# A change to a kernel

A Trainium2 kernel in raw Bass. Each change is traced through the code before it is run; then its result is given, and at the end why.

## The inputs

From the reference program:

~~~python
D_MODEL = 1024
BATCH = 1
SEQ = 256
DEPTH = 1
DIFF_HEADS = D_MODEL // 256
DIFF_QK_DIM = 64
DIFF_V_DIM = 2 * DIFF_QK_DIM
DIFF_WIDTH = DIFF_HEADS * DIFF_V_DIM
MOBA_HEADS = D_MODEL // 128
MOBA_HEAD_DIM = 64
MOBA_WIDTH = MOBA_HEADS * MOBA_HEAD_DIM
MOBA_BLOCK = 256
MOBA_TOPK = 3
MIX_WIDTH = DIFF_WIDTH + MOBA_WIDTH
Q_BLOCK = 128
DIFF_QK_COLS = DIFF_HEADS * 2 * DIFF_QK_DIM
IN_COLS = 2 * DIFF_QK_COLS + DIFF_WIDTH + 3 * MOBA_WIDTH
REL_BUCKETS = 32
REL_MAX_DIST = 128
N_BIAS_COLS = 2 * DIFF_HEADS + MOBA_HEADS
PEER_HEADS = 8
PEER_NKEYS = 128
PEER_N_EXPERTS = PEER_NKEYS * PEER_NKEYS
PEER_KEY_DIM = 128
PEER_TOPK = 16
PEER_CHUNK = 128
NORM_EPS = 1e-6
NEG_INF = -1e30
kernel_name = 'hymba_diffattn_moba_peer_block'
_drawn_inputs = setup_inputs
def setup_inputs(seed: int = 0) -> dict:
    key = jax.random.key(seed)
    ks = jax.random.split(key, 18)
    D = D_MODEL
    f32 = jnp.float32
    nrm = lambda k, shape, s: jax.random.normal(k, shape, f32) * s
    return {
        'x': nrm(ks[0], (BATCH, SEQ, D), 1.0),
        'c': nrm(ks[1], (BATCH, D), 1.0),
        'rel_bias': nrm(ks[2], (REL_BUCKETS, N_BIAS_COLS), 0.5),
        'w_ada': nrm(ks[3], (DEPTH, D, 6 * D), D ** -0.5),
        'b_ada': nrm(ks[4], (DEPTH, 6 * D), 0.02),
        'norm1_g': 1.0 + nrm(ks[5], (DEPTH, D), 0.05),
        'w_in': nrm(ks[6], (DEPTH, D, IN_COLS), D ** -0.5),
        'diff_lambda': nrm(ks[7], (DEPTH, 4, DIFF_QK_DIM), 0.1),
        'diff_subln_g': 1.0 + nrm(ks[8], (DEPTH, DIFF_V_DIM), 0.05),
        'w_out': nrm(ks[9], (DEPTH, MIX_WIDTH, D), MIX_WIDTH ** -0.5),
        'norm2_g': 1.0 + nrm(ks[10], (DEPTH, D), 0.05),
        'peer_wq': nrm(ks[11], (DEPTH, D, PEER_HEADS * 2 * PEER_KEY_DIM), D ** -0.5),
        'peer_keys': nrm(ks[12], (DEPTH, PEER_HEADS, 2, PEER_NKEYS, PEER_KEY_DIM), PEER_KEY_DIM ** -0.5),
        'peer_u': nrm(ks[13], (DEPTH, PEER_N_EXPERTS, D), D ** -0.5),
        'peer_v': nrm(ks[14], (DEPTH, PEER_N_EXPERTS, D), PEER_HEADS ** -0.5),
        'final_g': 1.0 + nrm(ks[15], (D,), 0.05),
    }
def setup_inputs(seed=0):
    import zlib
    import numpy as np
    out = dict(_drawn_inputs(seed))
    spreads = {}
    factors = {}
    for name, (base, spread) in spreads.items():
        noise = np.random.default_rng([zlib.crc32(name.encode()), seed]).standard_normal(out[name].shape)
        drawn = base * np.exp(spread * noise) if base else spread * noise
        out[name] = __import__('jax').numpy.asarray(drawn.astype(out[name].dtype))
    for name, factor in factors.items():
        out[name] = (out[name] * factor).astype(out[name].dtype)
    return out
~~~

## The kernel

This version passes the check below. Parts that the changes do not touch are left out, as marked.

~~~python
from contextlib import ExitStack
import concourse.bass as bass
from concourse import mybir
P = 128
D = 1024
SEQ = 256
DC = D // P
TT = SEQ // P
DIFF_HEADS = 4
MOBA_HEADS = 8
DH = 64
GW = 256
MAPS = 2 * DIFF_HEADS + MOBA_HEADS
PAIRS = MAPS // 2
UNITS = TT * PAIRS
REL_BUCKETS = 32
HEADS = 8
TOPK = 16
HK = HEADS * TOPK
KEYS = 128
LISTS = 2 * HEADS
BLOCKS = 128
STREAM = 2 * BLOCKS
RAW = 5
# ... lines 25 to 31 stand in the diff
GATE_AT = 52
GT = 4
# ... lines 34 to 38 left out
EPS = 1e-6
MASKED = -1e30
LAMBDA_INIT = 0.8 - 0.6
QK_SCALE = DH ** -0.5
TABLE = P - 1 + SEQ
LOG_BUCKETS = [16, 19, 21, 24, 27, 31, 35, 40, 46, 52, 59, 67, 77, 87, 99, 113]
PIECE = DC * D
ALU = mybir.AluOpType
ACT = mybir.ActivationFunctionType
AX = mybir.AxisListType
# ... lines 49 to 56 left out
def hybrid_peer_layer(nc, x, c_col, c_row, rel_t, w_mod, w_gate, cols, b_row, lam, final_g,
                      w_in, w_out, wq, keys_t, u_t, v_b, out):
    base = (nc.sbuf_base + 31) // 32 * 32
    with ExitStack() as ctx:
        ctx.enter_context(nc.sbuf_tensor("arena", [P, 52900], F32))
        def at(name, word, shape, dt=F32):
            return nc.alloc_sbuf_tensor_at(name, shape, dt, offset=base + 4 * word)
        def sem(name):
            return ctx.enter_context(nc.semaphore(name))
        R = [0, PIECE, 2 * PIECE, 3 * PIECE, 4 * PIECE]
        RAW0, X0, M0, G20, S0 = 40960, 45056, 47104, 51200, 52224
        act = at("act", 0, [P, BLOCKS, SEQ])
# ... lines 69 to 83 stand in the diff
        probT = at("probT", R[1] + 6144, [P, 2, 4, P])
        g1b = at("g1b", R[1] + 7168, [P, D])
        qk = at("qk", R[3], [P, 2 * PAIRS, SEQ])
        nat = at("nat", R[3] + 4096, [P, TT, D])
        acc = at("acc", R[3] + 6144, [P, D])
        crow = at("crow", R[3] + 7168, [P, D])
# ... lines 90 to 99 left out
        part = at("part", R[2] + 1280, [P, 2, HEADS, TOPK])
# ... lines 101 to 107 left out
        h2r = at("h2r", R[4] + 4096, [P, 2, DC, SEQ], F32R)
# ... lines 109 to 111 left out
        acc_g2 = at("acc_g2", RAW0, [P, D])
# ... lines 113 to 117 left out
        diag = at("diag", RAW0 + 1536, [P, TT, P])
        hT = at("hT", RAW0 + 2048, [P, DC, SEQ])
        xs = at("xs", X0, [P, TT, D])
        bias = at("bias", M0, [P, MAPS, SEQ])
        diff_out = at("diff_out", M0, [P, TT, 512])
        head_junk = at("head_junk", M0 + 1024, [P, TT * DIFF_HEADS, P])
        keys = at("keys", M0 + 2048, [P, LISTS, KEYS])
# ... lines 125 to 134 left out
        ident = at("ident", S0, [P, P])
# ... lines 136 to 148 left out
        bcol = small_cols[:, 0:4 * DC].rearrange("p (n c) -> p n c", n=4)
# ... lines 150 to 152 left out
        a2 = sm("a2", [P, 2, DC])
        sq = sm("sq", [P, 3, TT])
        rstd = sm("rstd", [P, 3, TT])
        sq_cols = sm("sq_cols", [P, TT, D // GW])
# ... lines 157 to 168 left out
        banks = ctx.enter_context(nc.psum_tensor("banks", [P, 8, 512], F32))
        bank = [banks[:, n, :] for n in range(8)]
        scratch = nc.dram_tensor("bias_table", [MAPS, TABLE], F32, kind="Internal")
        c_in, small_in, lam_sem, rel_in, g1row_in, g2row_in, fin_in = map(
            sem, ("c_in", "small_in", "lam_sem", "rel_in", "g1row_in", "g2row_in", "fin_in"))
        x_in = [sem(f"x_in{t}") for t in range(TT)]
        shift_in = [sem(f"shift_in{c}") for c in range(DC)]
# ... lines 176 to 182 stand in the diff
        bias_in = [sem(f"bias_in{n}") for n in range(2)]
        const_ready, ones_ready, pool_step = map(sem, ("const_ready", "ones_ready", "pool_step"))
# ... lines 185 to 191 stand in the diff
        rstd_ready, xn_ready = map(sem, ("rstd_ready", "xn_ready"))
        xT_ready, hT_ready, h_high, h_split, proj_out = map(
            sem, ("xT_ready", "hT_ready", "h_high", "h_split", "proj_out"))
        group_high, group_low, out_low, query_low, group_done = map(
            sem, ("group_high", "group_low", "out_low", "query_low", "group_done"))
        scores_ready, logits_ready, max_ready, exp_done, attn_ready = map(
            sem, ("scores_ready", "logits_ready", "max_ready", "exp_done", "attn_ready"))
        pT_ready, pT_out, pv_done, pv_out, head_sq, nat_ready = map(
            sem, ("pT_ready", "pT_out", "pv_done", "pv_out", "head_sq", "nat_ready"))
        mixT_ready, mix_high, mix_split, x1_ready = map(sem, ("mixT_ready", "mix_high", "mix_split", "x1_ready"))
        x2T_ready, h2T_even, h2T_odd, h2_high, h2_split = map(
            sem, ("x2T_ready", "h2T_even", "h2T_odd", "h2_high", "h2_split"))
# ... lines 204 to 210 left out
        wh_ready, wl_ready, peer_ready, x2_ready, final_ready = map(
            sem, ("wh_ready", "wl_ready", "peer_ready", "x2_ready", "final_ready"))
        block = ctx.enter_context(nc.Block())
        GROUPS = [(n, col) for n in ("win0", "win1a", "win1b", "win2", "wo", "wq0", "wq1")
                  for col in range(0, wide_of[n], GW)]
# ... lines 216 to 247 stand in the diff
            return GT * min(max(n - GATE_AT, 0), NG)
# ... lines 249 to 255 left out
        def _(sp):
            def load(name, dst, src):
                sp.dma_start(dst[:, :, :], src).then_inc(loaded[name], 16)
# ... lines 259 to 284 left out
            sp.wait_ge(sc1_ready, DC)
            load("win1b", full["win1b"], w_in[1][:, :, D // 2:D])
            sp.wait_ge(table_out, 16)
# ... lines 288 to 313 stand in the diff
                    sp.wait_ge(block_used, n - RAW + 1)
                sp.dma_start(raw[n % RAW][:, :], u_t[n] if n < BLOCKS else v_b[n - BLOCKS]
                             ).then_inc(raw_full[n % RAW], 16)
            sp.wait_ge(wl_ready, BLOCKS)
# ... lines 318 to 324 left out
        def _(pool):
# ... lines 326 to 334 left out
            half = REL_BUCKETS // 2
            nc.gpsimd.tensor_copy(table[:, P - 1:P - 1 + half], rel[:, 0:half]).then_inc(table_built, 1)
            for n, lo in enumerate(LOG_BUCKETS):
                hi = (LOG_BUCKETS + [SEQ])[n + 1]
                nc.gpsimd.tensor_copy(table[:, P - 1 + lo:P - 1 + hi],
                                      rel[:, half + n:half + n + 1].broadcast_to([MAPS, hi - lo])
# ... lines 341 to 358 stand in the diff
                                            high_slot(w)[:, :, e * P:(e + 1) * P].bitcast(F32), ALU.subtract
                                            ).then_inc(group_low, 1)
# ... lines 361 to 365 left out
        def _(sc):
# ... lines 367 to 377 left out
            nc.scalar.activation(rstd[:, 0, :], sq[:, 0, :], ACT.Sqrt).then_inc(rooted, 1)
            sc.wait_ge(rstd_ready, 1)
            sc.wait_ge(squared, 1)
            nc.scalar.activation(nat[:, 0, :], xs[:, 0, :], ACT.Copy, scale=rstd[:, 0, 0:1]).then_inc(xn_ready, 1)
# ... lines 382 to 391 stand in the diff
                c = 2 * b
                sc.wait_ge(mod_ready, nth)
                n, col = place(c)
# ... lines 395 to 399 left out
                nc.scalar.activation(dst[:, 0, c:c + 2, :], hT[:, c:c + 2, :], ACT.Copy).then_inc(done, 1)
            def proj_copy(g):
                sc.wait_ge(group_done, g + 1)
                kind, n = GIVES[g]
                src = bank[whole_bank(g) if g < WHOLE else 4 - g % 2]
                if kind == "v":
                    if g == 2:
                        sc.wait_ge(lam_ready, 2)
                        sc.wait_ge(table_out, 16)
                    nc.scalar.activation(v[:, :, n:n + GW], src.rearrange("p (t n) -> p t n", t=TT), ACT.Copy
                                         ).then_inc(proj_out, 1)
                else:
                    n += PAIRS if kind == "k" else 0
                    nc.scalar.activation(qk[:, n:n + 2, :].rearrange("p a s -> p (a s)"), src, ACT.Copy,
                                         scale=QK_SCALE if kind == "q" else 1.0).then_inc(proj_out, 1)
            def exps(a):
                nk = (unit(a)[1] + 1) * P
                sc.wait_ge(max_ready, a + 1)
                if a >= 2:
                    sc.wait_ge(pT_ready, a - 1)
                for m in range(2):
                    nc.scalar.activation(prob[:, a % 2, m, 0:nk], logit[:, a % 2, m, 0:nk], ACT.Exp,
                                         bias=nmax[:, a, m:m + 1], accum_out=psum_[:, a, m:m + 1]
                                         ).then_inc(exp_done, 1)
            def pT_copy(a):
# ... lines 425 to 429 left out
                nc.scalar.activation(probT[:, a % 2, 0:n, :].rearrange("p n q -> p (n q)"),
                                     bank[pT_bank(a)][:, 0:n * P], ACT.Copy).then_inc(pT_out, 1)
            for c in range(DC):
                n, col = x_place(c)
                sc.wait_ge(mod_ready, c + 1)
# ... lines 435 to 464 stand in the diff
                    nc.scalar.activation(diff_out[:, :, :], banks[:, 6:8, :], ACT.Copy).then_inc(pv_out, 1)
                if a == UNITS - 2:
                    sc.wait_ge(var_ready, 2)
                    nc.scalar.activation(hrs[:, :], hsq[:, :], ACT.Sqrt).then_inc(rooted, 1)
# ... lines 469 to 559 left out
        def _(pe):
            def to_columns(src, done, chunks, place, scaled=False):
                for c in chunks:
                    for t in range(TT):
                        b, col = place(c)
                        dst, here = bank[b][:, col + t * P:col + (t + 1) * P], src[:, t, c * P:(c + 1) * P]
                        if scaled:
                            last = nc.tensor.matmul(dst, here, diag[:, t, :], start=True, stop=True)
                        else:
                            last = nc.tensor.transpose(dst, here, ident[:, :])
# ... lines 570 to 616 stand in the diff
                        if g == 0 and e == 0 and c % 2 == 0:
# ... lines 618 to 622 left out
                for e in range(2):
                    out, here = bank[4 + g][:, e * GW:(e + 1) * GW], slice(e * P, (e + 1) * P)
                    for c in range(DC):
# ... lines 626 to 654 stand in the diff
            for c in range(DC):
                if c in (2, 4):
# ... lines 657 to 673 stand in the diff
                moba, t, _ = unit(a)
                if moba:
# ... lines 676 to 687 stand in the diff
                        last = nc.tensor.transpose(bank[pT_bank(a)][:, n * P:(n + 1) * P],
                                                   prob[:, a % 2, m, kb * P:(kb + 1) * P], ident[:, :])
                last.then_inc(pT_ready, 1)
# ... lines 691 to 699 stand in the diff
                for m in range(1 + moba):
                    w, c0 = (DH, (2 * j + m) * DH) if moba else (P, j * P)
                    v0 = 512 * moba + c0
                    for kb in range(t + 1):
# ... lines 704 to 727 stand in the diff
            weigh(UNITS - 1)
# ... lines 729 to 736 left out
            to_columns(nat, x2T_ready, range(DC), place_h2)
# ... lines 738 to 746 stand in the diff
            pe.wait_ge(loaded["keys"], 16)
# ... lines 748 to 817 left out
            for n in range(BLOCKS):
                if n == TURN_AT:
                    pe.wait_ge(chosen_ready, 1)
                    for t in range(TT):
                        for k in range(3):
                            last = nc.tensor.transpose(bank[6 + t][:, k * P:(k + 1) * P], chosen[:, t, k, :],
                                                       ident[:, :])
                        last.then_inc(cT_ready, 1)
# ... lines 826 to 832 stand in the diff
        @block.vector
        def _(ve):
            steps = [0]
            ada_steps = [0]
            def link(ins):
                steps[0] += 1
                ins.then_inc(v_step, 1)
                ve.wait_ge(v_step, steps[0])
            def add_chunk(dst, w, c, done=None):
                if c == 0:
                    ins = nc.vector.tensor_scalar(dst[:, :], w[:, 0, :], cact[:, 0:1], None, ALU.mult)
                else:
                    ve.wait_ge(ada_step, ada_steps[0])
                    ins = nc.vector.scalar_tensor_tensor(out=dst[:, :], in0=w[:, c, :], scalar=cact[:, c:c + 1],
                                                         in1=dst[:, :], op0=ALU.mult, op1=ALU.add)
                if c < DC - 1:
                    ins.then_inc(ada_step, 1)
                    ada_steps[0] += 1
                else:
                    ins.then_inc(done, 1)
            def mod_chunk(w, a, kind, col, c):
# ... lines 854 to 880 stand in the diff
            def odd_chunk(a, b, nth, place, src_ready, odd):
                c = 2 * b + 1
                ve.wait_ge(mod_ready, nth)
                n, col = place(c)
# ... lines 885 to 887 left out
            def rest(dst, b, high, done):
                two = slice(2 * b, 2 * b + 2)
                ve.wait_ge(high, b + 1)
                nc.vector.tensor_tensor(dst[:, 1, two, :], hT[:, two, :], dst[:, 0, two, :].bitcast(F32),
                                        ALU.subtract).then_inc(done, 1)
# ... lines 893 to 916 left out
            for n in range(2):
                nc.vector.tensor_tensor_reduce(out=lam_t[:, n, :], in0=lam_in[:, 2 * n * DH:(2 * n + 1) * DH],
                                               in1=lam_in[:, (2 * n + 1) * DH:(2 * n + 2) * DH], scale=1.0,
                                               scalar=0.0, op0=ALU.mult, op1=ALU.add,
# ... lines 921 to 929 stand in the diff
            nc.vector.tensor_scalar(sub08[:, :], sub, 1.0 - LAMBDA_INIT, None, ALU.mult)
            def logits(a):
# ... lines 932 to 944 stand in the diff
                                        negate=True).then_inc(max_ready, 1)
            def combine(a):
                _, t, j = unit(a)
                nk = (t + 1) * P
                ve.wait_ge(exp_done, 2 * (a + 1))
                link(nc.vector.reciprocal(rsum[:, a, :], psum_[:, a, :]))
                link(nc.vector.tensor_scalar(rlam[:, a:a + 1], rsum[:, a, 1:2], neglam[:, 0:1], None, ALU.mult))
                link(nc.vector.tensor_scalar(prob[:, a % 2, 1, 0:nk], prob[:, a % 2, 1, 0:nk], rlam[:, a:a + 1],
                                             None, ALU.mult))
# ... lines 954 to 991 stand in the diff
                        nc.vector.tensor_tensor(nat[:, t, 0:512].rearrange("p (h d) -> p h d", d=P),
# ... lines 993 to 1015 left out
                                            ALU.subtract).then_inc(mix_split, 1)
# ... lines 1017 to 1023 stand in the diff
                cols = slice(g * GW, (g + 1) * GW)
                ve.wait_ge(group_done, WO + g + 1)
                link(nc.vector.tensor_tensor(nat[:, :, cols], bank[4 + g].rearrange("p (t n) -> p t n", t=TT),
                                             spread(g1b[:, cols], 1, TT), ALU.mult))
                nc.vector.tensor_tensor(xs[:, :, cols], xs[:, :, cols], nat[:, :, cols], ALU.add
# ... lines 1029 to 1045 stand in the diff
            nc.vector.tensor_scalar(sq[:, 1, :], sq[:, 1, :], 1.0 / D, EPS, ALU.mult, ALU.add).then_inc(var_ready, 1)
            ve.wait_ge(rooted, 3)
            nc.vector.reciprocal(rstd[:, 1, :], rstd[:, 1, :]).then_inc(rstd_ready, 1)
            ve.wait_ge(rstd_ready, 2)
            nc.vector.tensor_scalar(nat[:, 0, :], xs[:, 0, :], rstd[:, 1, 0:1], None, ALU.mult).then_inc(xn_ready, 1)
            for b in range(DC // 2):
                odd_chunk(a2, b, DC + 1, place_h2, x2T_ready, h2T_odd)
                if b:
                    rest(h2r, b - 1, h2_high, h2_split)
# ... lines 1055 to 1063 stand in the diff
                for k in range(0, TOPK, 8):
# ... lines 1065 to 1204 left out
    rows = {
        "x": np.asarray(x)[0],
        "c_col": column(np.asarray(c)[0]),
        "rel_t": np.ascontiguousarray(np.asarray(rel_bias)[:, maps].T),
        "c_row": np.ascontiguousarray(np.asarray(c).reshape(1, D)),
        "w_mod": np.ascontiguousarray(np.asarray(w_ada)[0].reshape(D, 6, DC, P).transpose(1, 3, 2, 0)[[0, 1, 3, 4]]),
# ... lines 1211 to 1230 left out
~~~

## The check

Each version is built for the chip and then run in the instruction-level simulator with its race detector on. The run must end, and the outputs must be finite and agree with the reference within bounds. A version can fail by a data race, a semaphore race, a deadlock, NaN or inf, wrong values, a read of memory that it has not written, or a refusal by the build. The simulator fills memory that was never written with NaN and refuses most reads of bytes that still belong to an earlier tile.

## Change 1, to the kernel above

~~~diff
--- before.py
+++ after.py
@@ -25,7 +25,7 @@
 HI = 3
 WS = 3
 WHOLE = 6
-LATE = 13
+LATE = 12
 EXP_AT = 38
 POOL_LOW = 46
 TURN_AT = 46
@@ -69,15 +69,15 @@
         sc1_w = at("sc1_w", R[0], [P, DC, D])
         sh1_w = at("sh1_w", R[2], [P, DC, D])
         g1_w = at("g1_w", R[4], [P, DC, D])
-        sc2_w = at("sc2_w", R[0], [P, DC, D])
-        sh2_w = at("sh2_w", R[2], [P, DC, D])
+        early = at("early", R[1], [P, DC // 2, D])
+        sc2_w = [at("sc2_w", R[0] + 4096, [P, DC // 2, D]), early]
+        sh2_w = [at("sh2_w", R[0], [P, DC // 2, D]), early]
         g2_w = at("g2_w", R[1], [P, DC, D])
         place = {"win0": R[4], "win1a": R[1] + 4096, "win1b": R[0], "win2": R[2], "wo": R[4], "wq0": R[0], "wq1": R[2]}
         wide_of = {n: D // 2 if n in ("win1a", "win1b") else D for n in place}
         full = {n: at(n, w, [P, DC, wide_of[n]]) for n, w in place.items()}
-        low_of = {n: at(n + "_low", w, [P, DC, wide_of[n]], F32R) for n, w in place.items()}
-        high_of = [at("high0", R[3] + 4096, [P, DC, GW], F32R), at("high1", RAW0 + 2048, [P, DC, GW], F32R),
-                   at("high2", R[3], [P, DC, GW], F32R), at("high3", R[3] + 2048, [P, DC, GW], F32R)]
+        low_of = {n: at(n + "_low", place[n], [P, DC, D], F32R) for n in ("wo", "wq0", "wq1")}
+        high_of = [at("high0", R[3], [P, DC, GW], F32R), at("high1", R[3] + 2048, [P, DC, GW], F32R)]
         hh = at("hh", R[1], [P, 2, DC, SEQ], F32R)
         logit = at("logit", R[1] + 4096, [P, 2, 2, SEQ])
         prob = at("prob", R[1] + 5120, [P, 2, 2, SEQ])
@@ -176,7 +176,7 @@
         scale_in = [sem(f"scale_in{c}") for c in range(DC)]
         win0_in = [sem(f"win0_in{c}") for c in range(DC)]
         win1a_in = [sem(f"win1a_in{c}") for c in range(DC)]
-        names = ("win1b", "win2", "g1", "sc2", "sh2", "wo", "wq0", "g2", "wq1", "keys")
+        names = ("win1b", "win2", "g1", "sc2a", "sc2b", "sh2a", "sh2b", "wo", "wq0", "g2", "wq1", "keys")
         loaded = {n: sem(f"loaded_{n}") for n in names}
         raw_full = [sem(f"raw_full{n}") for n in range(RAW)]
         table_built, table_out, out_done = map(sem, ("table_built", "table_out", "out_done"))
@@ -185,7 +185,7 @@
         cact_ready, squared, rooted, diag_ready, lam_exp, lam_ready = map(
             sem, ("cact_ready", "squared", "rooted", "diag_ready", "lam_exp", "lam_ready"))
         v_step = sem("v_step")
-        ada_step = sem("ada_step")
+        ada_step, sc2_read, sh2_read = map(sem, ("ada_step", "sc2_read", "sh2_read"))
         crow_in, crow_ready, sc1_ready, sh1_ready, mod_ready = map(
             sem, ("crow_in", "crow_ready", "sc1_ready", "sh1_ready", "mod_ready"))
         var_ready, acc_ready, rows_ready, rows_read = map(sem, ("var_ready", "acc_ready", "rows_ready", "rows_read"))
@@ -216,32 +216,26 @@
         N_IN, N_OUT = 12, 4
         WO, WQ = N_IN, N_IN + N_OUT
         GIVES = [(kind, n * (GW if kind == "v" else 2)) for n in range(4) for kind in "qkv"]
-        STEPS = [(g, e, third) for g in range(WHOLE, N_IN) for e in range(2) for third in range(3)]
-        FIRST = 3
-        FILL = [3, 2, 3, 2, 3, 2, 3, 3, 2, 3, 2, 3, 2]
+        STEPS = [(g, e, quarter) for g in range(WHOLE, N_IN) for e in range(2) for quarter in range(4)]
+        FIRST = 4
+        FILL = [4, 4, 3, 4, 4, 3, 4, 4, 3, 4, 4, 3]
         assert FIRST + sum(FILL) == len(STEPS) and len(FILL) == LATE
         def steps_at(a):
             return STEPS[FIRST + sum(FILL[:a]):FIRST + sum(FILL[:a + 1])]
         def done_at(a):
-            return [g for g, e, third in steps_at(a) if (e, third) == (1, 2)]
-        def early(g, a):
-            return (g, 1, 2) in steps_at(a)[:3]
+            return [g for g, e, quarter in steps_at(a) if (e, quarter) == (1, 3)]
         def high_slot(w):
-            return high_of[w % 2 if w < N_IN else 2 + w % 2]
-        ADA = ["g1", "sc2", "sh2", "g2"]
-        ada_w = {"g1": g1_w, "sc2": sc2_w, "sh2": sh2_w, "g2": g2_w}
+            return high_of[w % 2]
         def unit(a):
             return a // 8, a // 2 % TT, a // 4 % 2 * 2 + a % 2
-        def score_banks(a):
-            return (3, 4) if a > LATE and (a - LATE) % 2 else (0, 1)
+        def score_bank(a):
+            return a % 2
         def pT_bank(a):
-            return 5 if a > LATE and (a - LATE) % 2 else 2
+            return (2, 5)[a % 2]
         def whole_bank(g):
             return (0, 1, 2, 5, 6, 7)[g]
         def x_place(c):
             return 3 + c // 2 % 2, c % 2 * SEQ
-        def same_banks(a):
-            return a if a <= LATE else a - 1
         def s_bank(g):
             return (4, 5, 2, 3)[g % 4]
         def gated_before(n):
@@ -288,26 +282,28 @@
             load_bias(0)
             sp.wait_ge(sh1_ready, DC)
             load("win2", full["win2"], w_in[2])
+            load("sc2a", sc2_w[0], w_mod[3][:, 0:DC // 2, :])
+            load("sc2b", sc2_w[1], w_mod[3][:, DC // 2:DC, :])
             load_bias(1)
             sp.wait_ge(group_done, WHOLE)
+            load("g1", g1_w, w_gate[0])
             sp.dma_start(g1b[:, :], b_row[0:1, :].broadcast_to([P, D])).then_inc(g1row_in, 16)
             sp.dma_start(g2b[:, :], b_row[1:2, :].broadcast_to([P, D])).then_inc(g2row_in, 16)
-            load("g1", g1_w, w_gate[0])
             sp.wait_ge(group_done, 8)
-            load("sc2", sc2_w, w_mod[3])
+            load("sh2a", sh2_w[0], w_mod[2][:, 0:DC // 2, :])
+            sp.wait_ge(sc2_read, DC)
+            load("sh2b", sh2_w[1], w_mod[2][:, DC // 2:DC, :])
             sp.wait_ge(acc_ready, 1)
             load("wo", full["wo"], w_out)
             sp.wait_ge(group_done, N_IN)
-            load("sh2", sh2_w, w_mod[2])
-            sp.wait_ge(acc_ready, 2)
+            load("wq1", full["wq1"], wq[1])
+            sp.wait_ge(sh2_read, DC)
             load("wq0", full["wq0"], wq[0])
             sp.wait_ge(logits_ready, UNITS)
             load("keys", keys, keys_t)
-            sp.wait_ge(acc_ready, 3)
-            load("wq1", full["wq1"], wq[1])
             sp.wait_ge(x1_ready, N_OUT)
             load("g2", g2_w, w_gate[1])
-            sp.wait_ge(rows_ready, 3)
+            sp.wait_ge(rows_ready, 2)
             sp.wait_ge(h2_split, DC // 2)
             for n in range(STREAM):
                 if n >= RAW:
@@ -341,18 +337,13 @@
                                       ).then_inc(table_built, 1)
             pool.wait_ge(table_built, 2 + len(LOG_BUCKETS))
             pool.dma_start(scratch.ap(), table[:, :]).then_inc(table_out, 16)
-            for w, (name, col) in list(enumerate(GROUPS))[WHOLE:]:
-                if w == WO:
-                    pool.wait_ge(pv_out, 1)
-                    nc.gpsimd.tensor_tensor(head_junk[:, :, :].rearrange("p h d -> p (h d)"),
-                                            diff_out[:, :, :].rearrange("p t d -> p (t d)"),
-                                            diff_out[:, :, :].rearrange("p t d -> p (t d)"), ALU.mult
-                                            ).then_inc(head_sq, 1)
-                if WO <= w <= WQ:
-                    continue
-                if w == WQ + 1:
-                    pool.wait_ge(query_low, 2)
-                pool.wait_ge(group_high, w - WHOLE + 1)
+            pool.wait_ge(pv_out, 1)
+            nc.gpsimd.tensor_tensor(head_junk[:, :, :].rearrange("p h d -> p (h d)"),
+                                    diff_out[:, :, :].rearrange("p t d -> p (t d)"),
+                                    diff_out[:, :, :].rearrange("p t d -> p (t d)"), ALU.mult).then_inc(head_sq, 1)
+            pool.wait_ge(query_low, 2)
+            for w, (name, col) in list(enumerate(GROUPS))[WQ + 1:]:
+                pool.wait_ge(group_high, w - WO + 1)
                 for e in range(2):
                     c = slice(col + e * P, col + (e + 1) * P)
                     nc.gpsimd.tensor_tensor(low_of[name][:, :, c], full[name][:, :, c],
@@ -382,10 +373,7 @@
             def high_group(w):
                 name, col = GROUPS[w]
                 sc.wait_ge(loaded[name], 16)
-                if w == WHOLE + 1:
-                    sc.wait_ge(h_split, DC // 2)
-                if w > WHOLE:
-                    sc.wait_ge(group_done, w - 1)
+                sc.wait_ge(group_done, w - 1 if w >= WO + 2 else N_IN)
                 nc.scalar.activation(high_slot(w)[:, :, :], full[name][:, :, col:col + GW], ACT.Copy
                                      ).then_inc(group_high, 1)
             def high_columns(dst, a, b, nth, place, src_ready, even, odd, done):
@@ -435,30 +423,16 @@
                 sc.wait_ge(xT_ready, c // 2 * 2 + 2)
                 nc.scalar.activation(hT[:, c, :], bank[n][:, col:col + SEQ], ACT.Identity, scale=a1[:, 0, c:c + 1],
                                      bias=a1[:, 1, c:c + 1]).then_inc(hT_ready, 1)
-            for b in range(DC // 2):
-                sc.wait_ge(hT_ready, 2 * b + 2)
-                nc.scalar.activation(hh[:, 0, 2 * b:2 * b + 2, :], hT[:, 2 * b:2 * b + 2, :], ACT.Copy
-                                     ).then_inc(h_high, 1)
             sc.wait_ge(lam_ready, 2)
             nc.scalar.activation(lexp[:, :], lsum[:, :], ACT.Exp).then_inc(lam_exp, 1)
-            high_group(WHOLE)
             for g in range(WHOLE):
                 proj_copy(g)
-            high_group(WHOLE + 1)
+            exps(0)
             for a in range(UNITS):
-                if a < LATE:
-                    exps(a)
-                    for g in (done_at(a - 1) if a else []):
-                        if g + 2 < N_IN and not early(g, a - 1):
-                            high_group(g + 2)
-                    for g in done_at(a):
-                        proj_copy(g)
-                        if g + 2 < N_IN and early(g, a):
-                            high_group(g + 2)
-                elif a == LATE:
-                    exps(a)
-                if a >= LATE and a + 1 < UNITS:
+                if a + 1 < UNITS:
                     exps(a + 1)
+                for g in done_at(a) if a < LATE else []:
+                    proj_copy(g)
                 pT_copy(a)
                 if a == 8:
                     sc.wait_ge(pv_done, 8)
@@ -570,47 +544,31 @@
                     last.then_inc(done, 1)
             def mod_row(src, half, dst):
                 return nc.tensor.matmul(dst, ones[:, :], src[:, half * 512:half * 512 + 512], start=True, stop=True)
-            def group_step(w, x, dst, rows, e, third, x_split=None):
+            def query_group(w, dst, first):
                 name, col = GROUPS[w]
                 high, low = high_slot(w), low_of[name]
-                out = dst[:, e * 256:(e + 1) * 256]
-                here = slice(e * P, (e + 1) * P)
-                if third < 2:
-                    if e == 0 and third == 0:
-                        pe.wait_ge(group_high, w - WHOLE + 1)
-                    for c in range(third * DC // 2, (third + 1) * DC // 2):
-                        if x_split is not None and e == 0 and c % 2 == 0:
-                            pe.wait_ge(x_split, c // 2 + 1)
+                pe.wait_ge(group_high, w - WO + 1)
+                for e in range(2):
+                    out = dst[:, e * 256:(e + 1) * 256]
+                    for c in range(DC):
+                        if first and e == 0 and c % 2 == 0:
+                            pe.wait_ge(h2_split, c // 2 + 1)
                         for part in range(2):
-                            if rows:
-                                nc.tensor.matmul(out, x[:, part, c, here], high[:, c, :],
-                                                 start=(c == 0 and part == 0), stop=False)
-                            else:
-                                nc.tensor.matmul(out, high[:, c, here], x[:, part, c, :],
-                                                 start=(c == 0 and part == 0), stop=False)
-                    return
-                if w == WQ:
-                    pe.wait_ge(query_low, e + 1)
-                else:
-                    pe.wait_ge(group_low, 2 * (w - WHOLE - (5 if w > WQ else 0)) + (2 if rows else 1 + e))
-                for c in range(DC):
-                    if rows:
-                        last = nc.tensor.matmul(out, x[:, 0, c, here], low[:, c, col:col + GW],
+                            nc.tensor.matmul(out, high[:, c, e * P:(e + 1) * P], h2r[:, part, c, :],
+                                             start=(c == 0 and part == 0), stop=False)
+                    if w == WQ:
+                        pe.wait_ge(query_low, e + 1)
+                    else:
+                        pe.wait_ge(group_low, 2 * (w - WQ - 1) + 1 + e)
+                    for c in range(DC):
+                        last = nc.tensor.matmul(out, low[:, c, col + e * P:col + (e + 1) * P], h2r[:, 0, c, :],
                                                 start=False, stop=(c == DC - 1))
-                    else:
-                        last = nc.tensor.matmul(out, low[:, c, col + e * P:col + (e + 1) * P], x[:, 0, c, :],
-                                                start=False, stop=(c == DC - 1))
-                if e == 1:
-                    last.then_inc(group_done, 1)
-            def group(w, x, dst, rows, x_split=None):
-                for e in range(2):
-                    for third in range(3):
-                        group_step(w, x, dst, rows, e, third, x_split)
+                last.then_inc(group_done, 1)
             def out_group(g):
                 w = WO + g
                 name, col = GROUPS[w]
                 high, low = high_slot(w), low_of[name]
-                pe.wait_ge(group_high, w + 1 - WHOLE)
+                pe.wait_ge(group_high, g + 1)
                 for e in range(2):
                     out, here = bank[4 + g][:, e * GW:(e + 1) * GW], slice(e * P, (e + 1) * P)
                     for c in range(DC):
@@ -626,29 +584,34 @@
                         last = nc.tensor.matmul(out, hh[:, 0, c, here], low[:, c, col:col + GW],
                                                 start=False, stop=(c == DC - 1), skip_group_check=True)
                 last.then_inc(group_done, 1)
-            def proj_step(g, e, third):
-                if g >= WHOLE + 2 and (e, third) == (0, 0):
-                    pe.wait_ge(proj_out, g - 1)
-                group_step(g, hh, bank[4 - g % 2], GIVES[g][0] == "v", e, third, h_split if g == WHOLE else None)
+            def plain(g, e, chunks, dst, first, final):
+                name, col = GROUPS[g]
+                out = dst[:, e * 256:(e + 1) * 256]
+                for c in chunks:
+                    if GIVES[g][0] == "v":
+                        last = nc.tensor.matmul(out, hT[:, c, e * P:(e + 1) * P], full[name][:, c, col:col + GW],
+                                                start=(first and c == 0 and e == 0), stop=(c == DC - 1),
+                                                skip_group_check=True)
+                    else:
+                        last = nc.tensor.matmul(out, full[name][:, c, col + e * P:col + (e + 1) * P], hT[:, c, :],
+                                                start=(first and c == 0 and e == 0), stop=(c == DC - 1),
+                                                skip_group_check=True)
+                if final:
+                    last.then_inc(group_done, 1)
+            def proj_step(g, e, quarter):
+                if (e, quarter) == (0, 0):
+                    pe.wait_ge(loaded[GROUPS[g][0]], 16)
+                    if g >= WHOLE + 2:
+                        pe.wait_ge(proj_out, g - 1)
+                plain(g, e, range(2 * quarter, 2 * quarter + 2), bank[4 - g % 2], True, (e, quarter) == (1, 3))
             def whole_chunk(c):
                 pe.wait_ge(hT_ready, c + 1)
                 pe.wait_ge(win0_in[c], 16)
                 for g in range(WHOLE):
-                    name, col = GROUPS[g]
-                    if name == "win1a" and col == 0:
+                    if g == 4:
                         pe.wait_ge(win1a_in[c], 16)
                     for e in range(2):
-                        out = bank[whole_bank(g)][:, e * 256:(e + 1) * 256]
-                        if GIVES[g][0] == "v":
-                            last = nc.tensor.matmul(out, hT[:, c, e * P:(e + 1) * P], full[name][:, c, col:col + GW],
-                                                    start=(c == 0 and e == 0), stop=(c == DC - 1),
-                                                    skip_group_check=True)
-                        else:
-                            last = nc.tensor.matmul(out, full[name][:, c, col + e * P:col + (e + 1) * P], hT[:, c, :],
-                                                    start=(c == 0 and e == 0), stop=(c == DC - 1),
-                                                    skip_group_check=True)
-                    if c == DC - 1:
-                        last.then_inc(group_done, 1)
+                        plain(g, e, [c], bank[whole_bank(g)], True, e == 1 and c == DC - 1)
             pe.wait_ge(const_ready, 2)
             pe.wait_ge(xn_ready, TT)
             to_columns(nat, xT_ready, range(4), x_place)
@@ -657,17 +620,16 @@
                     pe.wait_ge(hT_ready, c)
                     to_columns(nat, xT_ready, range(c + 2, c + 4), x_place)
                 whole_chunk(c)
-            for step in STEPS[:FIRST]:
-                proj_step(*step)
             def scores(a):
                 moba, t, j = unit(a)
                 j += DIFF_HEADS * moba
                 nk = (t + 1) * P
-                if a > 0:
-                    pe.wait_ge(logits_ready, same_banks(a))
+                if a >= 2:
+                    pe.wait_ge(logits_ready, a - 1)
+                pe.wait_ge(proj_out, 3 * (a // 4) + 2)
                 for m in range(2):
                     rows = slice(m * DH, (m + 1) * DH)
-                    last = nc.tensor.matmul(bank[score_banks(a)[m]][:, 0:nk], qk[rows, j, t * P:(t + 1) * P],
+                    last = nc.tensor.matmul(bank[score_bank(a)][:, m * nk:(m + 1) * nk], qk[rows, j, t * P:(t + 1) * P],
                                             qk[rows, PAIRS + j, 0:nk], start=True, stop=True)
                 last.then_inc(scores_ready, 1)
             def transposes(a):
@@ -676,12 +638,10 @@
                     pe.wait_ge(exp_done, 2 * (a + 1))
                 else:
                     pe.wait_ge(attn_ready, a + 1)
-                if a > 0:
-                    pe.wait_ge(pT_out, same_banks(a))
+                if a >= 2:
+                    pe.wait_ge(pT_out, a - 1)
                 if a == 0:
-                    pe.wait_ge(proj_out, 3)
-                if a == LATE + 1:
-                    pe.wait_ge(rows_read, 2)
+                    pe.wait_ge(proj_out, WHOLE)
                 for m in range(1 + moba):
                     for kb in range(t + 1):
                         n = m * (t + 1) + kb
@@ -691,9 +651,7 @@
             def weigh(a):
                 moba, t, j = unit(a)
                 pe.wait_ge(pT_out, a + 1)
-                if a == 0:
-                    pe.wait_ge(proj_out, WHOLE)
-                if a >= 8 and a % 4 == 0:
+                if a % 4 == 0:
                     pe.wait_ge(proj_out, 3 * (a // 4 + 1))
                 if a == 8:
                     pe.wait_ge(pv_out, 1)
@@ -704,24 +662,21 @@
                         last = nc.tensor.matmul(bank[6 + t][:, c0:c0 + w], probT[:, a % 2, m * (t + 1) + kb, :],
                                                 v[:, kb, v0:v0 + w], start=(kb == 0), stop=(kb == t))
                 last.then_inc(pv_done, 1)
-            pe.wait_ge(proj_out, 2)
             scores(0)
+            scores(1)
+            for step in STEPS[:FIRST]:
+                proj_step(*step)
             for a in range(UNITS):
                 for step in steps_at(a) if a < LATE else []:
                     proj_step(*step)
-                if a in (10, 11):
+                if a == LATE:
+                    pe.wait_ge(proj_out, N_IN)
                     pe.wait_ge(acc_ready, 1)
-                    if a == 11:
-                        pe.wait_ge(rows_read, 1)
-                    mod_row(acc[:, :], a - 10, bank[5]).then_inc(rows_ready, 1)
+                    for half in range(2):
+                        last = mod_row(acc, half, bank[3 + half])
+                    last.then_inc(rows_ready, 1)
                 transposes(a)
-                if a < LATE:
-                    if a % 4 == 3:
-                        pe.wait_ge(proj_out, 3 * (a // 4 + 1) + 2)
-                    scores(a + 1)
-                if a == LATE - 1:
-                    pe.wait_ge(proj_out, N_IN)
-                if LATE - 1 <= a < UNITS - 2:
+                if a + 2 < UNITS:
                     scores(a + 2)
                 if a >= 1:
                     weigh(a - 1)
@@ -738,9 +693,9 @@
             for g in range(LISTS // 2):
                 if g >= 4:
                     pe.wait_ge(q_out, g - 3)
-                group(WQ + g, h2r, bank[4 + g % 4], False, h2_split if g == 0 else None)
+                query_group(WQ + g, bank[4 + g % 4], g == 0)
                 if g == 5:
-                    pe.wait_ge(acc_ready, 4)
+                    pe.wait_ge(acc_ready, 2)
                     for half in range(2):
                         last = mod_row(acc_g2, half, bank[half])
                     last.then_inc(rows_ready, 1)
@@ -826,7 +781,7 @@
                 if 0 <= n - GATE_AT < NG:
                     gates(n - GATE_AT)
                 u_block(n)
-            pe.wait_ge(rows_read, 3)
+            pe.wait_ge(rows_read, 2)
             pe.wait_ge(s_out, TT * LISTS // 4)
             for j in range(BLOCKS):
                 v_block(j)
@@ -854,27 +809,19 @@
                 return nc.vector.tensor_tensor_reduce(out=w[:, c, :], in0=w[:, c, :], in1=crow[:, :], scale=1.0,
                                                       scalar=bcol[:, col, c:c + 1], op0=ALU.mult, op1=ALU.add,
                                                       accum_out=a[:, kind, c:c + 1])
-            def ada(k, chunks):
+            def gate_sum(dst, name, w, chunks):
                 for c in chunks:
                     if c == 0:
-                        ve.wait_ge(loaded[ADA[k]], 16)
-                    if k in (0, 3):
-                        add_chunk(acc if k == 0 else acc_g2, ada_w[ADA[k]], c, acc_ready)
-                    else:
-                        ins = mod_chunk(ada_w[ADA[k]], a2, k - 1, k + 1, c)
-                        if c == DC - 1:
-                            ins.then_inc(acc_ready, 1)
-            def root(n, nth, count):
-                ve.wait_ge(squared, count)
-                if n == 1:
-                    link(nc.vector.tensor_reduce(sq[:, 1, :], sq_cols[:, :, :], AX.X, ALU.add))
-                nc.vector.tensor_scalar(sq[:, n, :], sq[:, n, :], 1.0 / D, EPS, ALU.mult, ALU.add
-                                        ).then_inc(var_ready, 1)
-                ve.wait_ge(rooted, nth)
-                link(nc.vector.reciprocal(rstd[:, n, :], rstd[:, n, :]))
-                for t in range(TT):
-                    nc.vector.tensor_scalar(diag[:, t, :], ident[:, :], rstd[:, n, t:t + 1], None, ALU.mult
-                                            ).then_inc(diag_ready, 1)
+                        ve.wait_ge(loaded[name], 16)
+                    add_chunk(dst, w, c, acc_ready)
+            def mod2(name, w, kind, chunks, done):
+                for c in chunks:
+                    if c % (DC // 2) == 0:
+                        ve.wait_ge(loaded[name + "ab"[c // (DC // 2)]], 16)
+                    nc.vector.tensor_tensor_reduce(out=w[c // (DC // 2)][:, c % (DC // 2), :],
+                                                   in0=w[c // (DC // 2)][:, c % (DC // 2), :], in1=crow[:, :], scale=1.0,
+                                                   scalar=bcol[:, kind + 2, c:c + 1], op0=ALU.mult, op1=ALU.add,
+                                                   accum_out=a2[:, kind, c:c + 1]).then_inc(done, 1)
             def modulate(a, n, c):
                 nc.vector.scalar_tensor_tensor(out=a[:, 0, c], in0=a[:, 0, c], scalar=1.0, in1=gain[:, n, c],
                                                op0=ALU.add, op1=ALU.mult).then_inc(mod_ready, 1)
@@ -921,9 +868,6 @@
                                                accum_out=lsum[:, n:n + 1]).then_inc(lam_ready, 1)
             for c in range(2, DC):
                 mod_columns(c)
-            ve.wait_ge(cact_ready, 1)
-            for b in range(DC // 2):
-                rest(hh, b, h_high, h_split)
             ve.wait_ge(lam_exp, 1)
             link(nc.vector.scalar_tensor_tensor(out=neglam[:, :], in0=lexp[:, 1:2], scalar=-LAMBDA_INIT,
                                                 in1=lexp[:, 0:1], op0=ALU.add, op1=ALU.subtract))
@@ -932,13 +876,12 @@
                 moba, t, j = unit(a)
                 nk = (t + 1) * P
                 m0 = 2 * (j + DIFF_HEADS * moba)
-                b0 = score_banks(a)[0]
                 ve.wait_ge(scores_ready, a + 1)
                 if a >= 2:
                     ve.wait_ge(exp_done, 2 * (a - 1))
                 if a == 8:
                     ve.wait_ge(bias_in[1], 16)
-                nc.vector.tensor_tensor(logit[:, a % 2, :, 0:nk], banks[:, b0:b0 + 2, 0:nk],
+                nc.vector.tensor_tensor(logit[:, a % 2, :, 0:nk], bank[score_bank(a)][:, 0:2 * nk].rearrange("p (m k) -> p m k", m=2),
                                         bias[:, m0:m0 + 2, 0:nk][:, :, ::-1], ALU.add).then_inc(logits_ready, 1)
                 ve.wait_ge(logits_ready, a + 1)
                 nc.vector.tensor_reduce(nmax[:, a, :], logit[:, a % 2, :, 0:nk], AX.X, ALU.max,
@@ -954,38 +897,34 @@
                 nc.vector.scalar_tensor_tensor(out=prob[:, a % 2, 0, 0:nk], in0=prob[:, a % 2, 0, 0:nk],
                                                scalar=rsum[:, a, 0:1], in1=prob[:, a % 2, 1, 0:nk],
                                                op0=ALU.mult, op1=ALU.add).then_inc(attn_ready, 1)
-            def row_add(n, src, dst):
-                ve.wait_ge(rows_ready, n)
-                ve.wait_ge(g1row_in, 16)
-                nc.vector.tensor_tensor(dst, src, dst, ALU.add).then_inc(rows_read, 1)
+            def sums(a, n):
+                if 3 <= a < 7:
+                    mod2("sc2", sc2_w, 0, range(2 * a - 6 + n, 2 * a - 5 + n), sc2_read)
+                if 7 <= a < 11:
+                    gate_sum(acc, "g1", g1_w, range(2 * a - 14 + n, 2 * a - 13 + n))
+                if 11 <= a < 15:
+                    mod2("sh2", sh2_w, 1, range(2 * a - 22 + n, 2 * a - 21 + n), sh2_read)
             ve.wait_ge(bias_in[0], 16)
-            SUMS = {4: (0, 0), 5: (0, 2), 6: (0, 4), 7: (0, 6), 8: (1, 0), 9: (1, 2), 10: (1, 4), 11: (1, 6)}
-            def sums(a, n):
-                if a in SUMS:
-                    k, c = SUMS[a]
-                    ada(k, range(c + n, c + n + 1))
-            for a in range(8):
-                logits(a)
-                sums(a, 0)
-                combine(a)
-                sums(a, 1)
-            logits(8)
-            for a in range(8, UNITS):
-                if a in (10, 11):
-                    row_add(a - 9, bank[5], g1b[:, (a - 10) * 512:(a - 9) * 512])
-                if a < LATE:
-                    sums(a, 0)
-                    sums(a, 1)
+            ve.wait_ge(cact_ready, 1)
+            logits(0)
+            for a in range(UNITS):
                 if a + 1 < UNITS:
                     logits(a + 1)
+                sums(a, 0)
+                if a < 8:
+                    combine(a)
+                sums(a, 1)
                 if a == LATE:
                     ve.wait_ge(head_sq, 1)
                     link(nc.vector.tensor_reduce(hsq[:, :], head_junk[:, :, :], AX.X, ALU.add))
                     nc.vector.tensor_scalar(hsq[:, :], hsq[:, :], 1.0 / P, EPS, ALU.mult, ALU.add
                                             ).then_inc(var_ready, 1)
+                if a == LATE + 1:
+                    ve.wait_ge(rows_ready, 1)
+                    ve.wait_ge(g1row_in, 16)
+                    nc.vector.tensor_tensor(g1b[:, :], banks[:, 3:5, :].rearrange("p b n -> p (b n)"), g1b[:, :], ALU.add
+                                            ).then_inc(rows_read, 1)
                 if a == UNITS - 1:
-                    sums(a, 0)
-                    sums(a, 1)
                     ve.wait_ge(rooted, 2)
                     link(nc.vector.reciprocal(hrs[:, :], hrs[:, :]))
                     for t in range(TT):
@@ -1017,7 +956,7 @@
             def low_part(w, e, done):
                 name, col = GROUPS[w]
                 cols = slice(col + e[0] * P, col + e[1] * P)
-                ve.wait_ge(group_high, w + 1 - WHOLE)
+                ve.wait_ge(group_high, w - WO + 1)
                 nc.vector.tensor_tensor(low_of[name][:, :, cols], full[name][:, :, cols],
                                         high_slot(w)[:, :, e[0] * P:e[1] * P].bitcast(F32), ALU.subtract).then_inc(done, 1)
             def residual(g):
@@ -1029,17 +968,14 @@
                                         ).then_inc(x1_ready, 1)
             low_part(WO, (0, 2), out_low)
             low_part(WO + 1, (0, 2), out_low)
-            ada(2, range(0, 3))
+            ve.wait_ge(sc2_read, DC)
+            ve.wait_ge(sh2_read, DC)
+            modulate(a2, 1, slice(0, DC))
             residual(0)
             low_part(WO + 2, (0, 2), out_low)
-            ada(2, range(3, 4))
             residual(1)
             low_part(WO + 3, (0, 2), out_low)
-            ada(2, range(4, 6))
             residual(2)
-            ada(2, range(6, DC))
-            ve.wait_ge(acc_ready, 3)
-            modulate(a2, 1, slice(0, DC))
             residual(3)
             ve.wait_ge(squared, 1 + TT * N_OUT)
             link(nc.vector.tensor_reduce(sq[:, 1, :], sq_cols[:, :, :], AX.X, ALU.add))
@@ -1055,9 +991,9 @@
             rest(h2r, DC // 2 - 1, h2_high, h2_split)
             for e in range(2):
                 low_part(WQ, (e, e + 1), query_low)
-            ada(3, range(DC))
+            gate_sum(acc_g2, "g2", g2_w, range(DC))
             ve.wait_ge(g2row_in, 16)
-            ve.wait_ge(rows_ready, 3)
+            ve.wait_ge(rows_ready, 2)
             link(nc.vector.tensor_tensor(g2b[:, :], banks[:, 0:2, :].rearrange("p b n -> p (b n)"), g2b[:, :], ALU.add))
             nc.vector.tensor_scalar(g2b[:, :], g2b[:, :], 1.0 / GATE_SCALE, None, ALU.mult).then_inc(rows_read, 1)
             def top16(vals, idx, src, n):
~~~

### Trace

1. Hunks in order.
 - `LATE` 13→12.
 - `early` (R1, 4096 words) added. `sc2_w` becomes R0+4096 plus `early`; `sh2_w` becomes R0 plus `early`.
 - `high_of` has two slots on R3, and `low_of` covers only wo/wq0/wq1.
 - Semaphores sc2a/b, sh2a/b, `sc2_read` and `sh2_read` are added.
 - `STEPS` uses quarters, with a new `FILL`. `score_bank` is a%2 and `pT_bank` is (2,5)[a%2].
 - SP loads are reordered. Pool drops the groups before WO.
 - ScalarE: `high_group` wait changed, hh copies removed, `exps(a+1)` always ahead.
 - PE: `query_group`, `plain`, `proj_step`; scores in one bank; mod rows in banks 3,4.
 - VectorE: `gate_sum`, `mod2`, `sums`, one g1b add, earlier `modulate`, new counts.

2. Step counts. `STEPS` = 6·2·4 = 48. `FILL` = 4·(4+4+3) = 44, plus FIRST 4 = 48, and its length is 12, so the asserts hold. Cumulative ends for a=0..11: 8,12,15,19,23,26,30,34,37,41,45,48. Groups finish at 8,16,24,32,40,48: g6 at a=0, g7 at a=3, g8 at a=5, g9 at a=7, g10 at a=9, g11 at a=11.

3. Projection banks. g uses `bank[4 - g % 2]`. g8 starts at index 16 (a=3) and waits `proj_out` 7; g6 is copied at ScalarE a=0. g9 starts at a=5 and waits 8; g7 is copied at a=3. g10 starts at a=7 and waits 9 (g8, a=5). g11 starts at a=9 and waits 10 (g9, a=7). Before g6, banks 3/4 held xT, and `whole_chunk(7)` waited `hT_ready` 8. No bank is rewritten before its copy.

4. Start flags in `plain`: `start=(first and c == 0 and e == 0)`. The e=1 columns see no start, but the e=0 c=0 start cleared the whole bank's bits, so the first e=1 write overwrites. No other group starts in that bank in between. Values are right, and fp32 replaces the high/low split with no loss.

5. Score dependences. `scores(a)` waits `proj_out` 3·(a//4)+2: 2, 5, 8, 11. Units 0-3 need g0,g1; 4-7 need g3,g4; 8-11 need g6,g7; 12-15 need g9,g10. `scores(12)` is issued at PE a=10, and g10 is copied at ScalarE a=9. `scores(0)` and `scores(1)` use banks 0 and 1, freed by `proj_out` 2. For a≥2, `logits_ready` a-1 covers the read by `logits(a-2)` of the same bank.

6. Can the three engines form a cycle? First trip: scores(0), scores(1), g6 steps; VectorE logits(0), logits(1), combine(0); ScalarE exps(0), exps(1), proj_copy(6), pT_copy(0). transposes(0) waits attn_ready 1 and proj_out 6, both reachable. Middle, a=8: scores(10) needs logits_ready 9, then weigh(7) makes pv_done 8, which ScalarE awaits after pT_copy(8); weigh(8) at a=9 awaits pv_out. Late, a=12: proj_out 12 comes from ScalarE a=11, whose exps(12) needs scores(12) from PE a=10. At a=15 the `a + 2 < UNITS` and `a + 1 < UNITS` guards stop both. The order advances.

7. logit and prob slots. `logits(a+1)` waits exp_done 2a, so exps(a-1) has read the slot. `exps(a+1)` waits pT_ready a, so transposes(a-1) read prob. pT banks: transposes(a) waits pT_out a-1, covering a-2 in the same bank; banks 2 and 5 are freed by proj_out 6. The probT wait in `pT_copy` is left out; it is unchanged.

8. Score layout. For t=1, nk=256 and 2·nk=512 columns fill one bank exactly; the VectorE view `"p (m k) -> p m k"` matches. The second start clears bits, not finished data. However, `rows = slice(m * DH, (m + 1) * DH)` puts m=0 on partitions 0-63 and m=1 on 64-127: two different row tiles, now with no wait between them and one bank. The Trainium skill's PSUM page says TensorE writes from different row tiles into one bank × quadrant collide on silicon, and its tensor page says such tiles overlap. The earlier code used two banks. This is a real hardware hazard; it stays open whether the simulator models it, since both are TensorE writes in issue order to disjoint columns.

9. Arena. sc2a at R0+4096 follows `sc1_ready` DC. win1b keeps R0..4095, and sh2a there follows `group_done` 8. `early` is R1..R1+4095; win1a, logit, prob, probT and g1b lie at or above R1+4096. The new highs lie on qk, exactly where the old high2/high3 for WO onward lay. Those call sites are left out.

10. Is `early` disturbed by hh? hh is written only in the mix phase, after VectorE's nat work at a=15. The last `mod2` is at a=14 on the same strict FIFO, and the chain nat → PE → mixT_ready comes from later VectorE completions. Ordered.

11. Chunk ranges. sc2 at a=3..6 gives 0..7, g1 at a=7..10 gives 0..7, sh2 at a=11..14 gives 0..7. `kind + 2` gives bias columns 2 and 3, as before. `modulate` waits both read counters at 8, closing the same-engine hazard on a2.

12. SP order: sc2a/b need sc1_ready, table_out and sh1_ready; g1 needs 6 groups; sh2b needs VectorE a=6; wo needs a=10; wq1 needs PE a=11; wq0 needs a=14. VectorE waits for none of these loads before its own producing step.

13. Gate row. At PE a=12, proj_out 12 frees banks 3,4 and acc_ready 1 gives acc. VectorE reads `banks[:, 3:5, :]` at a=13 with one PSUM input. out_group(0) later uses bank 4, behind the mix chain from VectorE a=15.

14. Renumbering. `group_high` counts from WO in PE, Pool and VectorE alike. `group_low` for w=17 expects 1,2, and Pool makes 2 per group from WQ+1. acc_ready ends at 2, rows_ready 2, rows_read 2, with every printed wait matching. Pool's head_junk overwrites bias maps 4-7 after pv_out, which follows combine(7) and so logits(7). `root` disappears: the norms print `rstd_ready` paths it never incremented, so a hidden call is unlikely.

15. Weighing: the semaphores, slots and arena close. The riskiest new access is the pair of row-tile matmuls in `bank[score_bank(a)]`; reuse against VectorE is closed by `pe.wait_ge(logits_ready, a - 1)`, but nothing closes the tile overlap between the pair. If the check models it, the first failure would be a bank conflict (B). With in-order TensorE writes to disjoint columns, a pass is somewhat likelier.

Verdict before the run: it passes the check (chance of passing: 62 in 100).

### Result

The version failed with a data race.

~~~text
PsumBankConflict: PSUM bank conflict (core 0): PE WRITE(banks) and the earlier PE WRITE(banks) both use PSUM bank 0, partitions 0-31, and nothing orders them: the earlier instruction is PE instruction #113 and engine PE is only synchronized with PE instructions through #104. PSUM collision: two Tensor Engine matmuls from different row tiles (stationary operands at SBUF partitions 0 and 64, tiling mode 64x128) write the same PSUM bank quadrant (partitions 0-127 and 0-127) without ordering. The PE array runs different row tiles of one tiling mode concurrently; on trn2 this is NRT error 1004 (PSUM_COLLISION) at 4 or more fp32 columns per matmul and silently wrong sums at 1-2 columns.
Prior Instruction I-2876 :  PE Matmult wait:S[proj_out]>=2 out=[dt.float32@banks_set:[[4096, 128], [1, 128]]] in=[dt.float32@qk_74_set+2048:[[4096, 64], [1, 128]], dt.float32@qk_74_set:[[4096, 64], [1, 128]]] start_tensor_calc=True stop_tensor_calc=True tile_size=(64, 128) tile_position=(0, 0) 
Current Instruction I-2877 :  PE Matmult out=[dt.float32@banks_set+128:[[4096, 128], [1, 128]]] in=[dt.float32@qk_74_set+264192:[[4096, 64], [1, 128]], dt.float32@qk_74_set+262144:[[4096, 64], [1, 128]]] start_tensor_calc=True stop_tensor_calc=True tile_size=(64, 128) tile_position=(64, 0)  update:S[scores_ready]++1
~~~

## Trying a fix

Step 8 found this fault: the pair in `scores(a)` writes `bank[score_bank(a)]` from stationary operands at SBUF partitions 0 and 64. The message names PSUM bank 0 and PE synchronized only through #104, short of #113. A completion wait between the halves is missing; no other printed matmul slices partitions.

~~~diff
--- before.py
+++ after.py
@@ -186,4 +186,5 @@
             sem, ("cact_ready", "squared", "rooted", "diag_ready", "lam_exp", "lam_ready"))
         v_step = sem("v_step")
+        score_step = sem("score_step")
         ada_step, sc2_read, sh2_read = map(sem, ("ada_step", "sc2_read", "sh2_read"))
         crow_in, crow_ready, sc1_ready, sh1_ready, mod_ready = map(
@@ -630,4 +631,7 @@
                 for m in range(2):
                     rows = slice(m * DH, (m + 1) * DH)
+                    if m == 1:
+                        last.then_inc(score_step, 1)
+                        pe.wait_ge(score_step, a + 1)
                     last = nc.tensor.matmul(bank[score_bank(a)][:, m * nk:(m + 1) * nk], qk[rows, j, t * P:(t + 1) * P],
                                             qk[rows, PAIRS + j, 0:nk], start=True, stop=True)
~~~

The first half raises `score_step` on completion, and the second starts only after the wait for `a + 1`. Units run in order from 0 to 15, so each count is exact and the wait cannot deadlock. Reuse two units later still waits for `logits_ready`. `scores_ready`, the one-bank layout and the look-ahead stay. The risks are one more semaphore and a fault that the first stop hid in the reordered loads or in left-out lines; a pass is likelier than not. Chance of passing: 77 in 100.

The patched version passed the check.

The run confirms that one wait between the halves clears the conflict and that the version then passes; it was not run on a chip. The patch cures the fault: the first half has completed before the second may write the bank. It keeps the one-bank layout and the look-ahead, and gives up the overlap of the two halves within a unit. No other printed pair needs the same mend.

## Why change 1 failed

The deciding rule is on the Trainium skill's PSUM page and in the message: two TensorE writes from different row tiles of one tiling mode may not be in one bank × quadrant at the same time. Disjoint columns do not help. A chip would be harmed: a write of 128 columns is over the 4 from which error 1004 is raised. Before change 1, `score_banks(a)[m]` gave each half its own bank.

The trace in hindsight. Step 8 found the exact pair and cited the rule, then left it open "whether the simulator models it, since both are TensorE writes in issue order to disjoint columns". That reason does not hold: the tensor page that step 8 cites has row tiles overlapping, with starts about 4 ns apart, so issue order is no protection. The stated check runs with the race detector on, and the result files the `PsumBankConflict` as a data race.

Step 15 then chose a pass on that doubt. The printed diff sufficed: the old `(3, 4) ... else (0, 1)` kept the two maps apart, and the new line removed that separation with no wait added.

Step 8's remark that the second start clears bits, not finished data, is true but bears only on accumulation, not on the collision. The `FILL` ends, the group completions and the `proj_out` waits of steps 2, 3 and 5 hold when recounted. The `proj_out` waits order reuse of a bank after a projection group's copy, not the two writes within one unit.

To carry over. When a change packs matmul outputs into fewer PSUM banks, compare the operands' start partitions: writes from different row tiles of one tiling mode (here 0 and 64) that would land in one bank × quadrant need separate banks, or a wait or an explicit drain between them, whatever their columns or issue order.
